# A change to a kernel

A Trainium2 kernel in raw Bass for eight cores. Each change is traced through the code before it is run; then its result is given, and at the end why.

## The inputs

From the reference program:

~~~python
D_MODEL = 1024
BATCH = 8
SEQ = 2048
DEPTH = 2
D_MIX = D_MODEL
HEAD_DIM = 64
D_CONV = D_MIX // 4
D_SGU = D_MIX // 4
SGU_HEADS = D_SGU // HEAD_DIM
D_SB = D_MIX - D_CONV - D_SGU
SB_HEADS = D_SB // HEAD_DIM
D_IN = 2 * D_CONV + 2 * D_SGU + 3 * D_SB
CONV_K = 31
CHUNK = 128
Q_BLOCK = 128
FFN_CONV_K = 3
D_FF = ((8 * D_MODEL // 3 + 127) // 128) * 128
EPS = 1e-6
def setup_inputs(seed: int = 0) -> dict:
    key = jax.random.key(seed)
    ks = jax.random.split(key, 20)
    f32 = jnp.float32
    def nrm(k, shape, scale):
        return jax.random.normal(k, shape, f32) * scale
    return {
        "x": nrm(ks[0], (BATCH, SEQ, D_MODEL), 1.0),
        "g_mix": 1.0 + nrm(ks[1], (DEPTH, D_MODEL), 0.02),
        "w_in": nrm(ks[2], (DEPTH, D_MODEL, D_IN), D_MODEL ** -0.5),
        "conv_w": nrm(ks[3], (DEPTH, CONV_K, D_CONV), CONV_K ** -0.5),
        "conv_b": nrm(ks[4], (DEPTH, D_CONV), 0.02),
        "conv_ln_g": 1.0 + nrm(ks[5], (DEPTH, D_CONV), 0.02),
        "conv_ln_b": nrm(ks[6], (DEPTH, D_CONV), 0.02),
        "sgu_ln_g": 1.0 + nrm(ks[7], (DEPTH, D_SGU), 0.02),
        "sgu_ln_b": nrm(ks[8], (DEPTH, D_SGU), 0.02),
        "sgu_w": nrm(ks[9], (DEPTH, SGU_HEADS, CHUNK, CHUNK), 0.5 * CHUNK ** -0.5),
        "sgu_b": 1.0 + nrm(ks[10], (DEPTH, SGU_HEADS, CHUNK), 0.02),
        "g_out": 1.0 + nrm(ks[11], (DEPTH, D_MIX), 0.02),
        "w_out": nrm(ks[12], (DEPTH, D_MIX, D_MODEL), D_MIX ** -0.5),
        "g_ffn": 1.0 + nrm(ks[13], (DEPTH, D_MODEL), 0.02),
        "w_up": nrm(ks[14], (DEPTH, D_MODEL, 2 * D_FF), D_MODEL ** -0.5),
        "ffn_conv_w": nrm(ks[15], (DEPTH, FFN_CONV_K, 2 * D_FF), FFN_CONV_K ** -0.5),
        "ffn_conv_b": nrm(ks[16], (DEPTH, 2 * D_FF), 0.02),
        "w_down": nrm(ks[17], (DEPTH, D_FF, D_MODEL), D_FF ** -0.5),
        "g_final": 1.0 + nrm(ks[18], (D_MODEL,), 0.02),
    }
~~~

## The kernel

This version passes the check below. Parts that the changes do not touch are left out, as marked.

~~~python
import contextlib
from dataclasses import dataclass
import numpy as np
import ml_dtypes
import concourse.bass as bass
import concourse.mybir as mybir
from concourse.bass_utils import run_bass_kernel_spmd
F32 = mybir.dt.float32
F32R = mybir.dt.float32r
F16 = mybir.dt.float16
BF16 = mybir.dt.bfloat16
AF = mybir.ActivationFunctionType
ALU = mybir.AluOpType
L = 2
S = 2048
D = 1024
DFF = 2816
NQ = 4 * L
EPS = 1e-6
NEG = -30000.0
U_MAX = 2.0 ** 60
PV_CW = 0
PV_CB = 62
PV_LG = 64
PV_LB = 66
PV_GO = 68
PV_GM = 76
PV_GF = 84
PV_GL = 92
PV_FW = 100
PV_FB = 232
PV_SG = 276
PV_SB = 278
NPV = 280
ZB, WB, AVB = 0, 2, 4
DENSE = (5, 6, 7)
NU, NL, NP, NA, NSQ = 4, 3, 2, 2, 3
NG = 4
NTAP = 62
WIN_COLS = ((256, 384, 0, 128), (512, 640, 768, 896), (1536, 1664, 1792, 1920), (2048, 2176, 2304, 2432),
            (1024, 1152, 1280, 1408))
@dataclass
class Slot:
    bank: int
    before: int
    full: int
    after: int
@dataclass
# ... lines 49 to 66 left out
class Plan:
    def __init__(self):
# ... lines 69 to 87 left out
        self.att_in = {}
        self.down = {}
        self.xl_of = {}
        self.late = []
        self.late_bank = None
        self.sum = None
    def flush_sum(self):
        if self.sum:
            self.add("sum", **self.sum)
        self.sum = None
    def flush(self):
        for kind, f in self.late:
            self.steps.append((kind, f))
        self.late = []
        self.late_bank = None
    def add(self, kind, **f):
        self.steps.append((kind, f))
# ... lines 105 to 115 left out
    def spare(self, bank):
        s = Slot(bank, self.free[bank], self.full[bank], self.free[bank] + 1)
        self.free[bank] += 1
        return s
    def hold(self):
        s = self.slot(False)
        self.held.add(s.bank)
        return s
    def take(self, kind, l, col):
        n, r = len(self.jobs), len(self.ring)
        if n in (3, 4):
            self.jobs.append(Job(n, 1, kind, l, col, None, None, True))
            return n
        prev = self.ring[r - 3] if r >= 3 else None
        self.jobs.append(Job(r % 3, r // 3 + 1, kind, l, col, prev, None, n < 3))
        self.ring.append(self.jobs[n])
        return n
    def square(self, kind, first, last, slot, **f):
        self.flush_sum()
        self.add(kind, sq=self.n_sq, **f)
        self.sum = dict(sq=self.n_sq, slot=slot, first=first, last=last)
        self.n_sq += 1
    def rs(self, row, slot, scale, done):
        self.flush_sum()
        self.add("rs", row=row, r=self.n_rs, prev=self.rs_done[row], slot=slot, sq=self.n_sq, scale=scale)
        self.rs_done[row] = done
        self.held.discard(slot.bank)
        self.n_rs += 1
        return self.n_rs
def norm_steps(p, q, which, source, slot=None):
    s = slot or p.hold()
    for m in range(8):
# ... lines 148 to 160 left out
def load_panel(p, q, kind):
    p.add("xload", q=q, what=kind, h=p.n_h, xst=p.n_xst)
    p.n_p1 += 1
    return ("landed", p.n_p1)
def norm_in_steps(p, q, src):
    yield from norm_steps(p, q, "mix", src)
def fin_steps(p):
    for n in range(3):
        yield from norm_steps(p, 4 + n, "fin", ("spare", n), p.spare(ZB + n % 2))
        if n == 0:
            p.add("xfload", q=6, n=2)
        yield
def win_steps(p, q):
# ... lines 174 to 178 left out
    for c in range(5):
        n = p.take("in", l, c)
        for i in range(4):
# ... lines 182 to 192 left out
            yield
def sgu_steps(p, q):
    p.add("sg0", q=q)
    yield
    p.add("sg1", q=q)
    yield
    p.add("sg2", q=q)
    yield
    ms = [p.slot(), p.slot()]
    p.add("sg3", q=q, slots=ms)
    p.add("sg4", q=q, slots=ms)
    yield
    s = p.hold()
    for c in range(2):
        p.square("sg5", c == 0, c == 1, s, q=q, c=c)
    yield
    r = p.rs(1, s, 1.0 / 256, ("ysgu", 2 * (q + 1)))
    yield
    p.add("sg7", q=q, r=r, wout=p.wout.get(q - 1))
    yield
def conv_steps(p, q, parts):
    for i in range(parts):
        p.add("conv", q=q, lo=NTAP * i // parts, hi=NTAP * (i + 1) // parts)
        yield
def conv_tail_steps(p, q):
    p.add("ct0", q=q, slot=p.slot())
    yield
    s = p.hold()
    for c in range(2):
        p.square("ct1", c == 0, c == 1, s, q=q, c=c)
    yield
    r = p.rs(1, s, 1.0 / 256, ("ct", 6 * q + 4))
    yield
    p.add("ct3", q=q, r=r)
    yield
    p.add("ct4", q=q)
    s = p.hold()
    for c in range(2):
        p.square("ct5", c == 0, c == 1, s, q=q, c=c)
    yield
    r = p.rs(1, s, 1.0 / 256, ("yconv", 2 * (q + 1)))
    yield
    p.add("ct6", q=q, r=r, wout=p.wout.get(q - 1))
    yield
def yc_steps(p, q):
    s = p.hold()
    for k in range(4):
        p.square("yc0", k == 0, k == 3, s, q=q, k=k)
    yield
    r = p.rs(1, s, 1.0 / 512, ("yatt", 4 * (q + 1)))
    yield
    p.add("yc2", q=q, r=r, wout=p.wout.get(q - 1))
    yield
# ... lines 246 to 255 left out
def ffn_up_steps(p, q):
    l = q // 4
    p.add("hfix", q=q)
    need = p.n_h
    batch = []
    for gg in range(11):
        n = p.take("up", l, gg)
        for pi in range(2):
            g = 2 * gg + pi
            for which in range(2):
                s = p.slot()
                p.jobs[n].last = s
                p.h_last = s
                p.add("up", q=q, g=g, which=which, pi=pi, job=n, slot=s, need=need, xl=p.n_xl)
                p.flush()
                p.late_bank = s.bank
                p.late = [("taps", dict(q=q, g=g, which=which, slot=s))]
                if which == 1:
                    batch.append(g)
                    if len(batch) == 2:
                        p.late.append(("silu", dict(q=q, gs=tuple(batch))))
                        for b in batch:
                            p.late.append(("mult", dict(q=q, g=b, down=p.down.get(q - 1) if b == 0 else None)))
                        batch = []
                yield 8
    p.flush()
def ffn_down_steps(p, q):
    l = q // 4
    p.down[q] = []
    final = q == NQ - 1
    p.xl_of[q] = []
    store = None
    if not final:
        p.add("xlload", q=q, m=0, n=p.n_xl, xst=q + 1)
    for m in range(8):
        n = p.take("down", l, m)
        s = p.slot()
        p.jobs[n].last = s
        p.down[q].append(s)
        k = p.n_xl
        p.add("down", q=q, m=m, job=n, slot=s, n=k, final=final)
        if not final:
            p.n_xl += 1
            if store is not None:
                p.add("xlstore", **store)
            if m < 7:
                p.add("xlload", q=q, m=m + 1, n=p.n_xl, xst=q + 1)
            store = dict(q=q, m=m, n=k, slot=s)
            p.xl_of[q].append(k)
        yield 22
    if not final:
        p.add("xlstore", **store)
def att_beats(p, q):
    J = q % 4
    tiles = []
    for hp in range(4):
        for kb in range(4 * J + 3, -1, -1):
            tiles.append(Tile(p.n_tile, hp, kb, 128 * max(0, kb - 4 * J), kb == 4 * J + 3, kb == 0, p.n_pair))
            p.n_tile += 1
        p.n_pair += 1
    n = len(tiles)
    need = p.att_in[q]
    def z(i):
        p.add("zu", q=q, t=tiles[i], need=need["kq"] if i == 0 else ())
        p.add("clamp", t=tiles[i])
    z(0)
    p.add("zl", t=tiles[0])
    z(1)
    for i in range(n):
        p.add("w", t=tiles[i])
        if i + 1 < n:
            p.add("zl", t=tiles[i + 1])
        if i + 2 < n:
            z(i + 2)
        p.add("a", t=tiles[i])
        if i:
            p.add("v", q=q, t=tiles[i - 1], need=need["v"] if i == 1 else ())
            if tiles[i - 1].last:
                p.add("ycev", q=q, t=tiles[i - 1])
        yield
    p.add("v", q=q, t=tiles[n - 1], need=())
    p.add("ycev", q=q, t=tiles[n - 1])
    yield
def run(gen):
    for _ in gen:
        pass
def chain(*gens):
    for g in gens:
        yield from g
def due(total, k, n):
    return total * (k + 1) // n - total * k // n
def make_plan():
    p = Plan()
    casts = iter([(0, i) for i in range(5, 26)] + [(1, i) for i in range(26)])
    att = [att_beats(p, q) for q in range(NQ)]
    left = [16 * (q % 4 + 1) + 1 for q in range(NQ)]
    ahead = [round(0.16 * n) if q else 0 for q, n in enumerate(left)]
    n_beat = [0]
    def cast_next(after=None):
        li = next(casts, None)
        if li is not None:
            p.add("cast", l=li[0], i=li[1], after=after)
    def beats(q, n):
        for _ in range(min(n, left[q]) if q < NQ else 0):
            next(att[q])
            left[q] -= 1
            n_beat[0] += 1
            if n_beat[0] % (2 if q == 1 else 3) == 0:
                cast_next()
            if left[q] == 0:
                run(att[q])
    p.add("setup", l=0, slot=p.slot())
    src = load_panel(p, 0, "in")
    run(norm_in_steps(p, 0, src))
    src = load_panel(p, 1, "in")
    p.add("keep")
    conv = conv_steps(p, 0, 31)
    for k, _ in enumerate(win_steps(p, 0)):
        if k >= 7:
            next(conv)
        if k % 4 == 3:
            cast_next(3 if k < 4 else 4 if k < 8 else 5 + k // 4 - 2)
    for q in range(NQ):
        more = q + 1 < NQ
        extra = chain(sgu_steps(p, q), conv, conv_tail_steps(p, q))
        n_extra = 20
        total = left[q]
        if more:
            share_a = round(total * (0.2 if q != 3 else 0))
            share_d = round(total * (0.42 if q != 3 else 0.5))
        else:
            share_a, share_d = 0, round(total * 0.42)
        if q == 0:
            nxt = norm_in_steps(p, 1, src)
            share_a = 5
            for k in range(n_extra):
                next(extra, None)
                if k >= 8:
                    next(nxt, None)
                beats(0, due(total - share_a, k, n_extra))
            run(extra)
            run(nxt)
        else:
            share_u = total - share_a - share_d
            ups = ffn_up_steps(p, q - 1)
            for k in range(44):
                next(ups)
                for _ in range(due(n_extra, k, 44)):
                    next(extra, None)
                if q == 1 and k % 4 == 0:
                    cast_next()
                if k == 4 and more:
                    src = load_panel(p, q + 1, "in")
                beats(q, due(share_u, k, 44))
            run(ups)
            run(extra)
            nxt = norm_in_steps(p, q + 1, src) if more else iter(())
            beats(q, 1)
            for k, _ in enumerate(ffn_down_steps(p, q - 1)):
                for _ in range(2):
                    next(nxt, None)
                beats(q, due(share_d - 1, k, 8))
            run(nxt)
        src = load_panel(p, q, "re")
        yc = yc_steps(p, q)
        conv = iter(())
        if more:
            conv = conv_steps(p, q + 1, 31)
            for k, _ in enumerate(win_steps(p, q + 1)):
                if k >= 7:
                    next(conv)
                if 8 <= k < 15:
                    beats(q, due(share_a, k - 8, 7))
                if k == 7 and q == 3 or k == 14:
                    beats(q, left[q])
                if k > 15:
                    next(yc, None)
                if q == 3 and k == 5:
                    p.add("setup", l=1, slot=p.slot())
                if q == 0 and k in (5, 13):
                    cast_next()
        beats(q, left[q])
        run(yc)
        p.wout[q] = []
        if not more:
            for n in range(2):
                p.add("xfload", q=4 + n, n=n)
        nf = norm_steps(p, q, "ffn", ("wout", p.wout[q]))
        for k, _ in enumerate(wout_steps(p, q)):
            next(conv, None)
            if k:
                next(nf)
                beats(q + 1, due(ahead[q + 1] if more else 0, k, 9))
        next(nf)
        next(conv, None)
        next(nf)
        if more:
            beats(q + 1, due(ahead[q + 1], 8, 9))
        run(nf)
        if more:
            p.add("xst", q=q, slots=p.wout[q])
            p.n_xst += 1
    fin = fin_steps(p)
    for k, _ in enumerate(ffn_up_steps(p, NQ - 1)):
        if k % 15 >= 4:
            next(fin, None)
    for _ in ffn_down_steps(p, NQ - 1):
        next(fin, None)
    run(fin)
    run(norm_steps(p, NQ - 1, "fin", ("down", p.down[NQ - 1])))
    return p
def build():
    nc = bass.Bass("TRN2", target_bir_lowering=False)
    x_d = nc.dram_tensor("x", [4, 128, 8, 512], F32, kind="ExternalInput").ap()
    w_in_d = nc.dram_tensor("w_in", [L, 5, 128, 4096], F32, kind="ExternalInput").ap()
    w_out_d = nc.dram_tensor("w_out", [L, 2, 128, 4096], F32, kind="ExternalInput").ap()
    w_up_d = nc.dram_tensor("w_up", [L, 11, 128, 4096], F32, kind="ExternalInput").ap()
    w_down_d = nc.dram_tensor("w_down", [L, 8, 128, 2816], F32, kind="ExternalInput").ap()
    sgu_w_d = nc.dram_tensor("sgu_w", [L, 128, 4, 128], F32, kind="ExternalInput").ap()
    pvec_d = nc.dram_tensor("pvec", [L, 128, NPV], F32, kind="ExternalInput").ap()
    bs_d = nc.dram_tensor("bs", [L, 128, 2, 128], F32, kind="ExternalInput").ap()
    cb_d = nc.dram_tensor("cbf", [128, 256], BF16, kind="ExternalInput").ap()
    ch_d = nc.dram_tensor("cf16", [128, 256], F16, kind="ExternalInput").ap()
    cf_d = nc.dram_tensor("cf32", [128, 256], F32, kind="ExternalInput").ap()
    out_d = nc.dram_tensor("out", [4, 128, 8, 512], F32, kind="ExternalOutput").ap()
    xs_d = nc.dram_tensor("xs", [4, 128, 8, 512], F32, kind="Internal").ap()
    s_in_d = nc.dram_tensor("s_in", [L, 5, 128, 4096], BF16, kind="Internal").ap()
    s_out_d = nc.dram_tensor("s_out", [L, 2, 128, 4096], BF16, kind="Internal").ap()
    s_up_d = nc.dram_tensor("s_up", [L, 11, 128, 4096], BF16, kind="Internal").ap()
    s_down_d = nc.dram_tensor("s_down", [L, 8, 128, 2816], BF16, kind="Internal").ap()
    def weights(kind, l, i):
        if kind == "in":
            return w_in_d[l, i], s_in_d[l, i], i
        if kind == "out":
            return w_out_d[l, i], s_out_d[l, i], 5 + i
        if kind == "up":
            return w_up_d[l, i], s_up_d[l, i], 7 + i
        return w_down_d[l, i], s_down_d[l, i], 18 + i
    ALL_TILES = [("in", i) for i in range(5)] + [("out", i) for i in range(2)] + [("up", i) for i in range(11)] + [
        ("down", i) for i in range(8)]
    plan = make_plan()
    jobs = plan.jobs
    off = [16512]
    def alloc(name, shape, dt, at=None):
        size = int(np.prod(shape[1:])) * (4 if dt in (F32, F32R) else 2)
        size = (size + 31) // 32 * 32
        o = off[0] if at is None else at
        if at is None:
            off[0] += size
        assert o + size <= 229344, (name, o, size)
        return nc.alloc_sbuf_tensor_at(name, list(shape), dt, offset=o)
    cbf = alloc("cbf_sb", [128, 256], BF16)
    cf16 = alloc("cf16_sb", [128, 256], F16)
# ... lines 509 to 528 left out
    at = [alloc("at%d" % i, [128, 2, 512], BF16) for i in range(NA)]
    gv = [alloc("gv%d" % i, [128, 2, 512], F32) for i in range(NG)]
    halo = alloc("halo", [128, 2, 22, 2], F32)
    hfix = alloc("hfix", [128, 2, 22, 2], F32)
# ... lines 533 to 535 left out
    rs = [alloc("rs%d" % i, [128, 512], F32) for i in range(2)]
    yc = alloc("yc", [128, 4, 512], F32)
    vg_at = off[0]
    vg = alloc("vg", [128, 4, 256], F32)
# ... lines 540 to 547 left out
    triR = cf16[:, 128:256]
    ones32 = cf32[:, 0:128]
    triu = cf32[:, 128:256]
    ps = nc.alloc_psum_tensor("ps", [128, 4096], F32)
    def bank(b):
        return ps[:, 512 * b:512 * b + 512]
    def banks2(b, c0):
        return ps[:, 512 * b:512 * b + 1024].rearrange("p (h c) -> p h c", h=2)[:, :, c0:512]
    def xl(q, n):
        return gv[(22 * q + 18 + n % 2) % NG][:, 0, :]
    def wview(n):
        job = jobs[n]
        if job.kind == "down":
            return wb[job.place][:, 0:2816].rearrange("p (g c) -> p g c", g=22)
        return (wb[job.place][:, :] if job.place < 3 else wa[job.place - 3]).rearrange("p (k c) -> p k c", k=8)
    es = contextlib.ExitStack()
    def sem(name):
        return es.enter_context(nc.semaphore(name))
    with es:
        bank_full = [sem("bank_full%d" % b) for b in range(8)]
        bank_free = [sem("bank_free%d" % b) for b in range(8)]
        w_landed = [sem("w_landed%d" % i) for i in range(3)]
        first_landed = [sem("first_landed%d" % i) for i in range(5)]
        kept = [sem("kept%d" % i) for i in range(5)]
        cast_done = [sem("cast_done%d" % i) for i in range(26)]
        const_landed = [sem("const_landed%d" % i) for i in range(3)]
        pvec_landed = [sem("pvec_landed%d" % i) for i in range(2)]
        par_landed = [sem("par_landed%d" % i) for i in range(2)]
        setup_done = sem("setup_done")
        x_landed = sem("x_landed")
        x_stored = sem("x_stored")
        xl_landed = [sem("xl_landed%d" % i) for i in range(2)]
        xl_stored = [sem("xl_stored%d" % i) for i in range(2)]
        out_stored = sem("out_stored")
        xf_landed = [sem("xf_landed%d" % i) for i in range(3)]
# ... lines 583 to 612 left out
        silu_done = sem("silu_done")
        mul_done = sem("mul_done")
        block = es.enter_context(nc.Block())
        reader = {"h": h_ready, "fin": fin_done, "ct": ct_done, "yconv": yconv_done, "ysgu": ysgu_done,
                  "yatt": yatt_done}
        def wait_drained(eng, slots):
            most = {}
            for s in slots:
                most[s.bank] = max(most.get(s.bank, 0), s.after)
            for b, v in most.items():
                eng.wait_ge(bank_free[b], v)
        def wait_filled(eng, slots):
            most = {}
            for s in slots:
                most[s.bank] = max(most.get(s.bank, 0), s.full)
            for b, v in most.items():
                eng.wait_ge(bank_full[b], v)
        def pv(q, col):
            return pvecs[q // 4][:, col:col + 1]
        @block.tensor
        def _(pe):
            def take(s):
                if s.before:
                    pe.wait_ge(bank_free[s.bank], s.before)
            def weights_in(n):
                job = jobs[n]
                if job.direct:
                    pe.wait_ge(first_landed[job.col], 16)
                else:
                    pe.wait_ge(w_landed[job.place], 16 * (job.fills - 1))
            def setup(f):
                if f["l"] == 0:
                    for i in range(3):
                        pe.wait_ge(const_landed[i], 16)
                s = f["slot"]
                take(s)
                pe.wait_ge(setup_done, (5, 9)[f["l"]])
                for hd in range(4):
                    c, hh = hd // 2, hd % 2
                    ins = pe.matmul(bank(s.bank)[64 * hh:64 * hh + 64, 128 * c:128 * c + 128], lhsT=ones32[:, 0:64],
                                    rhs=wtmp[:, hd, :], start=True, stop=True, skip_group_check=True)
                ins.then_inc(bank_full[s.bank], 1)
            def add_square(f):
                s, n = f["slot"], f["sq"]
                if f["first"]:
                    take(s)
                pe.wait_ge(sq_ready, n + 1)
                pe.matmul(bank(s.bank), lhsT=onesR[:, :], rhs=sqr[n % NSQ][:, :], start=f["first"],
                          stop=f["last"]).then_inc(sq_used, 1)
# ... lines 662 to 686 left out
            def ct0(f):
                s = f["slot"]
                pe.wait_ge(conv_tap, NTAP * (f["q"] + 1))
                take(s)
                for c in range(2):
                    ins = pe.matmul(bank(s.bank), lhsT=ones32, rhs=acc[:, c, :], start=(c == 0), stop=(c == 1))
                ins.then_inc(bank_full[s.bank], 1)
# ... lines 694 to 749 left out
            def wout(f):
# ... lines 751 to 760 left out
                ins.then_inc(bank_full[s.bank], 1)
            def up(f):
                s = f["slot"]
                wv = wview(f["job"])
# ... lines 765 to 775 left out
                ins.then_inc(bank_full[s.bank], 1)
            def down(f):
                s = f["slot"]
                wv = wview(f["job"])
                weights_in(f["job"])
                pe.wait_ge(mul_done, 22 * (f["q"] + 1))
                take(s)
                for g in range(22):
                    ins = pe.matmul(bank(s.bank), lhsT=wv[:, g, :], rhs=actb[:, g, :], start=(g == 0), stop=(g == 21))
                ins.then_inc(bank_full[s.bank], 1)
# ... lines 786 to 791 left out
        def _(act):
            steps = [0]
            def mark(ins):
                ins.then_inc(act_step, 1)
                steps[0] += 1
                return steps[0]
            def setup(f):
                if f["l"] == 0:
                    for i in range(2):
                        act.wait_ge(pvec_landed[i], 16)
            def square_of(src, n):
                if n >= NSQ:
                    act.wait_ge(sq_used, n - NSQ + 1)
                act.activation(out=sqr[n % NSQ][:, :], in_=src, func=AF.Square).then_inc(sq_ready, 1)
            def normsq(f):
                kind, what = f["source"]
# ... lines 808 to 827 left out
            def win(f):
                q, c, i, s = f["q"], f["c"], f["i"], f["slot"]
                J = q % 4
# ... lines 831 to 858 left out
            def ct1(f):
                act.wait_ge(ct_done, 6 * f["q"] + f["c"] + 1)
                square_of(acc[:, f["c"], :], f["sq"])
            def ct4(f):
                q = f["q"]
                act.wait_ge(ct_done, 6 * q + 4)
                for c in range(2):
                    act.activation(out=acc[:, c, :], in_=acc[:, c, :], func=AF.Silu, scale=pv(q, PV_LG + c),
                                   bias=pv(q, PV_LB + c)).then_inc(ct_done, 1)
            def ct5(f):
                act.wait_ge(ct_done, 6 * f["q"] + 5 + f["c"])
                square_of(acc[:, f["c"], :], f["sq"])
            def sg1(f):
                q = f["q"]
                act.wait_ge(var_done, 4 * (q + 1))
                var = sgst[:, 24:32].rearrange("p (j two) -> p j two", two=2)[:, :, 1]
                k = mark(act.activation(out=sgst[:, 32:36], in_=var, func=AF.Ln, bias=EPS))
                act.wait_ge(act_step, k)
                act.activation(out=sgst[:, 32:36], in_=sgst[:, 32:36], func=AF.Exp, scale=-0.5).then_inc(vrs_done, 1)
            def sg5(f):
                act.wait_ge(yb_done, 2 * f["q"] + f["c"] + 1)
                square_of(ug[:, f["c"], :], f["sq"])
            def yc0(f):
                act.wait_ge(yc_done, 4 * f["q"] + f["k"] + 1)
                square_of(yc[:, f["k"], :], f["sq"])
            def zu(f):
                t = f["t"]
                if t.n >= NU:
                    act.wait_ge(a_done, t.n - NU + 1)
                act.wait_ge(z_full, t.n + 1)
                act.activation(out=u[t.n % NU][:, :, t.c0:512], in_=banks2(ZB, t.c0), func=AF.Exp,
                               scale=0.125).then_inc(u_raw, 1)
            def zl(f):
                t = f["t"]
                if t.n >= NL:
                    act.wait_ge(ws_full, t.n - NL + 2)
                act.wait_ge(u_ok, t.n + 1)
                act.activation(out=lt[t.n % NL][:, :, t.c0:512], in_=u[t.n % NU][:, :, t.c0:512], func=AF.Ln,
                               bias=1.0).then_inc(l_done, 1)
            def w(f):
                t = f["t"]
                if t.n >= NP:
                    act.wait_ge(a_done, t.n - NP + 1)
                act.wait_ge(ws_full, t.n + 1)
                act.activation(out=pt[t.n % NP][:, :, t.c0:512], in_=banks2(WB, t.c0), func=AF.Exp,
                               scale=-1.0).then_inc(p_done, 1)
            def ycev(f):
                t, q = f["t"], f["q"]
                act.wait_ge(av_done, t.n + 1)
                if t.hp == 0 and q:
                    act.wait_ge(yatt_done, 4 * q)
                act.activation(out=yc[:, t.hp, :], in_=bank(AVB), func=AF.Copy).then_inc(yc_done, 1)
            def up(f):
                q, g, which, s = f["q"], f["g"], f["which"], f["slot"]
                n = 22 * q + g
                ch = g + 22 * which
                if n >= NG:
                    act.wait_ge(mul_done, n - NG + 1)
                if g == 0 and which == 0:
                    act.wait_ge(hfix_done, q + 1)
                if q and g < 2 and which == 0:
                    act.wait_ge(xl_stored[g], 16 * (f["xl"] // 2))
                act.wait_ge(bank_full[s.bank], s.full)
                act.activation(out=halo[:, which, g, :], in_=bank(s.bank)[:, 510:512],
                               func=AF.Copy).then_inc(t0_done, 1)
                act.activation(out=gv[n % NG][:, which, :], in_=bank(s.bank), func=AF.Identity,
                               scale=pv(q, PV_FW + 3 * ch + 2), bias=pv(q, PV_FB + ch)).then_inc(t0_done, 1)
            def silu(f):
                for g in f["gs"]:
                    n = 22 * f["q"] + g
                    act.wait_ge(tap_done, 5 * n + 5)
                    act.activation(out=gv[n % NG][:, 0, :], in_=gv[n % NG][:, 0, :],
                                   func=AF.Silu).then_inc(silu_done, 1)
            do = {"setup": setup, "normsq": normsq, "rs": rs_row, "win": win, "ct1": ct1, "ct4": ct4, "ct5": ct5, "sg1": sg1,
                  "sg5": sg5, "yc0": yc0, "zu": zu, "zl": zl, "w": w, "ycev": ycev, "up": up, "silu": silu}
            for kind, f in plan.steps:
                if kind in do:
                    do[kind](f)
        @block.vector
        def _(dve):
            steps = [0]
            def mark(ins):
                ins.then_inc(dve_step, 1)
                steps[0] += 1
                return steps[0]
            def setup(f):
                l = f["l"]
                if l == 0:
                    dve.wait_ge(const_landed[2], 16)
                    dve.tensor_copy(out=onesR[:, :], in_=ones32).then_inc(setup_done, 1)
                    for i in range(2):
                        dve.wait_ge(pvec_landed[i], 16)
                        dve.tensor_scalar_mul(out=pvecs[i][:, PV_CW:PV_CW + 62], in0=pvecs[i][:, PV_CW:PV_CW + 62],
                                              scalar1=0.5).then_inc(setup_done, 1)
                for i in range(2):
                    dve.wait_ge(par_landed[i], 16 * (l + 1))
                n = (3, 7)[l]
                dve.tensor_tensor(out=wtmp[:, :, :], in0=wtmp[:, :, :], in1=bass.AP(cf32, 128, [[256, 128], [0, 4], [1, 128]]),
                                  op=ALU.mult).then_inc(setup_done, 1)
                dve.wait_ge(setup_done, n + 1)
                dve.tensor_copy(out=wsT[:, :, :], in_=wtmp[:, :, :]).then_inc(setup_done, 1)
                s = f["slot"]
                dve.wait_ge(bank_full[s.bank], s.full)
                for c in range(2):
                    dve.scalar_tensor_tensor(out=bsb[:, c, :], in0=bank(s.bank)[:, 128 * c:128 * c + 128],
                                             scalar=pvecs[l][:, PV_SB + c:PV_SB + c + 1], in1=bsb[:, c, :],
                                             op0=ALU.mult, op1=ALU.add).then_inc(setup_done, 1)
                dve.wait_ge(setup_done, n + 4)
                dve.engine_nop().then_inc(bank_free[s.bank], 1)
            def hmul(f):
                col = PV_GM if f["which"] == "mix" else PV_GF
                dve.wait_ge(rs_ready, f["r"])
                if f["last"] is not None:
                    dve.wait_ge(bank_full[f["last"].bank], f["last"].full)
                for m in range(8):
                    dve.scalar_tensor_tensor(out=h[:, m, :], in0=xp[:, m, :], scalar=pv(f["q"], col + m),
                                             in1=rs[0][:, :], op0=ALU.mult,
                                             op1=ALU.mult).then_inc(h_ready, 1)
            def finmul(f):
                dve.wait_ge(rs_ready, f["r"])
                kind, what = f["source"]
                buf = xf[what % 2] if kind == "spare" else xp
                for m in range(8):
                    dve.scalar_tensor_tensor(out=buf[:, m, :], in0=buf[:, m, :], scalar=pv(f["q"], PV_GL + m),
                                             in1=rs[0][:, :], op0=ALU.mult,
                                             op1=ALU.mult).then_inc(fin_done, 1)
            rolled = [0]
            def hcroll(f):
                q = f["q"]
                if q:
                    dve.wait_ge(conv_tap, NTAP * q)
                if q % 4 == 0:
                    rolled[0] = mark(dve.memset(hc[:, :, 0:30], 0.0))
                else:
                    rolled[0] = mark(dve.tensor_copy(out=hc[:, :, 0:30], in_=hc[:, :, 512:542]))
            val_slots = [None, None]
            def win(f):
                q, c, i, s = f["q"], f["c"], f["i"], f["slot"]
                J = q % 4
# ... lines 998 to 1004 left out
                elif c == 2:
                    dve.wait_ge(bank_full[s.bank], s.full)
                    dve.tensor_copy(out=kT[:, i, 512 * J:512 * J + 512],
                                    in_=bank(s.bank)).then_inc(bank_free[s.bank], 1)
            def conv(f):
                q = f["q"]
                if f["lo"] == 0:
# ... lines 1012 to 1022 left out
            def ct0(f):
                q, s = f["q"], f["slot"]
                dve.wait_ge(bank_full[s.bank], s.full)
                dve.wait_ge(conv_tap, NTAP * (q + 1))
                for c in range(2):
                    dve.scalar_tensor_tensor(out=acc[:, c, :], in0=bank(s.bank), scalar=-1.0 / 256, in1=acc[:, c, :],
                                             op0=ALU.mult, op1=ALU.add).then_inc(ct_done, 1)
                dve.wait_ge(ct_done, 6 * q + 2)
                dve.engine_nop().then_inc(bank_free[s.bank], 1)
            def ct3(f):
                dve.wait_ge(rs_ready, f["r"])
                for c in range(2):
                    dve.tensor_tensor(out=acc[:, c, :], in0=acc[:, c, :], in1=rs[1][:, :],
                                      op=ALU.mult).then_inc(ct_done, 1)
            def after_wout(f):
                if f["wout"] is not None:
                    wait_filled(dve, f["wout"])
            def ct6(f):
                q, r = f["q"], f["r"]
                after_wout(f)
                dve.wait_ge(ct_done, 6 * (q + 1))
                dve.wait_ge(rs_ready, r)
                for c in range(2):
                    dve.scalar_tensor_tensor(out=yT[:, c, :], in0=acc[:, c, :], scalar=pv(q, PV_GO + c),
                                             in1=rs[1][:, :], op0=ALU.mult, op1=ALU.mult).then_inc(yconv_done, 1)
            def sg0(f):
                q = f["q"]
                dve.wait_ge(gelu_done, q + 1)
                for j in range(4):
                    k = mark(dve.bn_stats(out=sgst[:, 6 * j:6 * j + 6], in_=vg[:, j, :]))
                for j in range(4):
                    dve.wait_ge(dve_step, k - 3 + j)
                    dve.bn_aggr(out=sgst[:, 24 + 2 * j:26 + 2 * j], in_=sgst[:, 6 * j:6 * j + 6]).then_inc(var_done, 1)
            def sg2(f):
                q = f["q"]
                dve.wait_ge(vrs_done, q + 1)
                for j in range(4):
                    dve.tensor_scalar(out=vn[:, j, :], in0=vg[:, j, :], scalar1=sgst[:, 24 + 2 * j:25 + 2 * j],
                                      scalar2=sgst[:, 32 + j:33 + j], op0=ALU.subtract,
                                      op1=ALU.mult).then_inc(vn_done, 1)
# ... lines 1063 to 1078 left out
            def sg7(f):
                q, r = f["q"], f["r"]
                after_wout(f)
                dve.wait_ge(rs_ready, r)
                for c in range(2):
                    dve.scalar_tensor_tensor(out=yT[:, 2 + c, :], in0=ug[:, c, :], scalar=pv(q, PV_GO + 2 + c),
                                             in1=rs[1][:, :], op0=ALU.mult, op1=ALU.mult).then_inc(ysgu_done, 1)
            def yc2(f):
                q, r = f["q"], f["r"]
                after_wout(f)
                dve.wait_ge(rs_ready, r)
                for k in range(4):
                    dve.scalar_tensor_tensor(out=yT[:, 4 + k, :], in0=yc[:, k, :], scalar=pv(q, PV_GO + 4 + k),
                                             in1=rs[1][:, :], op0=ALU.mult, op1=ALU.mult).then_inc(yatt_done, 1)
            def a(f):
                t = f["t"]
                if t.n >= NA:
                    dve.wait_ge(av_done, t.n - NA + 1)
                dve.wait_ge(p_done, t.n + 1)
                dve.tensor_tensor(out=at[t.n % NA][:, :, t.c0:512], in0=u[t.n % NU][:, :, t.c0:512],
                                  in1=pt[t.n % NP][:, :, t.c0:512], op=ALU.mult).then_inc(a_done, 1)
            def wout(f):
                s, m = f["slot"], f["m"]
                dve.wait_ge(x_landed, 16 * f["xre"])
                dve.wait_ge(bank_full[s.bank], s.full)
                dve.tensor_tensor(out=xp[:, m, :], in0=bank(s.bank), in1=xp[:, m, :],
                                  op=ALU.add).then_inc(bank_free[s.bank], 1)
            def hfix_row(f):
# ... lines 1107 to 1110 left out
                if q % 4 == 0:
                    dve.memset(hfix[:, :, :, :], 0.0).then_inc(hfix_done, 1)
                    return
                w = pvecs[q // 4][:, PV_FW:PV_FW + 132].rearrange("p (w g k) -> p w g k", w=2, k=3)
                k = mark(dve.tensor_tensor(out=hfix[:, :, :, 0], in0=halo[:, :, :, 0], in1=w[:, :, :, 0], op=ALU.mult))
# ... lines 1116 to 1120 left out
            def taps(f):
                q, g, which, s = f["q"], f["g"], f["which"], f["slot"]
                n = 22 * q + g
                ch = g + 22 * which
                dst = gv[n % NG]
                dve.wait_ge(t0_done, 2 * (44 * q + 2 * g + which) + 2)
                dve.scalar_tensor_tensor(out=dst[:, which, 1:512], in0=bank(s.bank)[:, 0:511],
                                         scalar=pv(q, PV_FW + 3 * ch + 1), in1=dst[:, which, 1:512], op0=ALU.mult,
                                         op1=ALU.add).then_inc(tap_done, 1)
                dve.wait_ge(tap_done, 5 * n + 2 * which + 1)
                dve.scalar_tensor_tensor(out=dst[:, which, 2:512], in0=bank(s.bank)[:, 0:510],
                                         scalar=pv(q, PV_FW + 3 * ch), in1=dst[:, which, 2:512], op0=ALU.mult,
                                         op1=ALU.add).then_inc(tap_done, 1)
                dve.wait_ge(tap_done, 5 * n + 2 * which + 2)
                if which:
                    if g == 0:
                        dve.wait_ge(hfix_done, q + 1)
                    dve.tensor_tensor(out=dst[:, :, 0:2], in0=dst[:, :, 0:2], in1=hfix[:, :, g, :],
                                      op=ALU.add).then_inc(tap_done, 1)
                dve.engine_nop().then_inc(bank_free[s.bank], 1)
            def down(f):
                s, m, n = f["slot"], f["m"], f["n"]
                dve.wait_ge(bank_full[s.bank], s.full)
                if f["final"]:
                    dst = xp[:, m, :]
                else:
                    dst = xl(f["q"], n)
                    dve.wait_ge(xl_landed[n % 2], 16 * (n // 2 + 1))
                dve.tensor_tensor(out=dst, in0=bank(s.bank), in1=dst, op=ALU.add).then_inc(bank_free[s.bank], 1)
            do = {"setup": setup, "hmul": hmul, "finmul": finmul, "hcroll": hcroll, "win": win, "conv": conv,
                  "ct0": ct0, "ct3": ct3, "ct6": ct6, "sg0": sg0, "sg2": sg2, "sg4": sg4, "sg7": sg7, "yc2": yc2,
                  "a": a, "wout": wout, "hfix": hfix_row, "taps": taps, "down": down}
            for kind, f in plan.steps:
                if kind in do:
                    do[kind](f)
        @block.gpsimd
        def _(pool):
            def cast(l, i):
                src, dst, n = weights(ALL_TILES[i][0], l, ALL_TILES[i][1])
                pool.dma_start(out=dst, in_=src).then_inc(cast_done[n], 16)
            def setup(f):
                if f["l"] == 0:
                    for i in range(5):
                        if i == 1:
                            pool.wait_ge(x_landed, 16)
                        dst = wb[i][:, :] if i < 3 else wa[i - 3]
                        pool.dma_start(out=dst, in_=w_in_d[0, i]).then_inc(first_landed[i], 16)
            def cast_step(f):
                if f["after"] in (3, 4):
                    pool.wait_ge(first_landed[f["after"]], 16)
                elif f["after"] is not None:
                    pool.wait_ge(cast_done[f["after"]], 16)
                cast(f["l"], f["i"])
            def clamp(f):
                t = f["t"]
                pool.wait_ge(u_raw, t.n + 1)
                ap = u[t.n % NU][:, :, t.c0:512]
                pool.tensor_scalar(out=ap, in0=ap, scalar1=U_MAX, scalar2=0.0, op0=ALU.min,
                                   op1=ALU.max).then_inc(u_ok, 1)
            def mult(f):
                n = 22 * f["q"] + f["g"]
                if n == 0:
                    for i in (3, 4):
                        pool.wait_ge(kept[i], 16)
                pool.wait_ge(silu_done, n + 1)
                pool.wait_ge(tap_done, 5 * n + 5)
                if f["down"]:
                    wait_filled(pool, f["down"])
                pool.tensor_tensor(out=actb[:, f["g"], :], in0=gv[n % NG][:, 0, :], in1=gv[n % NG][:, 1, :],
                                   op=ALU.mult).then_inc(mul_done, 1)
            do = {"setup": setup, "cast": cast_step, "clamp": clamp, "mult": mult}
            for kind, f in plan.steps:
                if kind in do:
                    do[kind](f)
        @block.sync
        def _(sp):
            issued = [0]
            def issue_up_to(n):
                while issued[0] <= min(n, len(jobs) - 1):
                    job = jobs[issued[0]]
                    if job.direct:
                        issued[0] += 1
                        continue
                    _, src, i = weights(job.kind, job.l, job.col)
                    if job.prev is not None:
                        sp.wait_ge(bank_full[job.prev.last.bank], job.prev.last.full)
                        if job.prev.direct:
                            sp.wait_ge(kept[job.prev.col], 16)
                    if job.kind == "in" and job.l == 0:
                        sp.wait_ge(kept[i], 16)
                    else:
                        sp.wait_ge(cast_done[i], 16 * (job.l if job.kind == "in" else job.l + 1))
                    cols = 2816 if job.kind == "down" else 4096
                    sp.dma_start(out=wb[job.place][:, 0:cols], in_=src).then_inc(w_landed[job.place], 16)
                    issued[0] += 1
            def setup(f):
                l = f["l"]
                if l == 0:
                    sp.dma_start(out=cf32[:, :], in_=cf_d).then_inc(const_landed[2], 16)
                    sp.dma_start(out=cbf[:, :], in_=cb_d).then_inc(const_landed[0], 16)
                    sp.dma_start(out=cf16[:, :], in_=ch_d).then_inc(const_landed[1], 16)
                    for i in range(2):
                        sp.dma_start(out=pvecs[i][:, :], in_=pvec_d[i]).then_inc(pvec_landed[i], 16)
                else:
                    sp.wait_ge(ysgu_done, 8)
                sp.dma_start(out=wtmp[:, :, :], in_=sgu_w_d[l]).then_inc(par_landed[0], 16)
                sp.dma_start(out=bsb[:, :, :], in_=bs_d[l]).then_inc(par_landed[1], 16)
            def keep(f):
                for i in range(5):
                    sp.wait_ge(first_landed[i], 16)
                    src = wb[i][:, :] if i < 3 else wa[i - 3]
                    sp.dma_start(out=s_in_d[0, i], in_=src).then_inc(kept[i], 16)
            def down_stored(q):
                for i in range(2):
                    last = max(k for k in plan.xl_of[q] if k % 2 == i)
                    sp.wait_ge(xl_stored[i], 16 * (last // 2 + 1))
            def xfload(f):
                q, n = f["q"], f["n"]
                sp.wait_ge(yatt_done, 4 * NQ)
                if n == 2:
                    sp.wait_ge(xf_stored[0], 16)
                down_stored(q)
                sp.dma_start(out=xf[n % 2][:, :, :], in_=xs_d[q % 4]).then_inc(xf_landed[n], 16)
            def xload(f):
# ... lines 1245 to 1249 left out
                if q >= 4:
                    down_stored(q - 4)
                src = x_d[q] if q < 4 else xs_d[q % 4]
                sp.dma_start(out=xp[:, :, :], in_=src).then_inc(x_landed, 16)
            def xst(f):
                wait_drained(sp, f["slots"])
                sp.dma_start(out=xs_d[f["q"] % 4], in_=xp[:, :, :]).then_inc(x_stored, 16)
            def xlload(f):
                n = f["n"]
                sp.wait_ge(x_stored, 16 * f["xst"])
                sp.wait_ge(mul_done, 22 * f["q"] + 20)
                if n >= 2:
                    sp.wait_ge(xl_stored[n % 2], 16 * (n // 2))
                sp.dma_start(out=xl(f["q"], n), in_=xs_d[f["q"] % 4][:, f["m"], :]).then_inc(xl_landed[n % 2], 16)
            def xlstore(f):
                n, s = f["n"], f["slot"]
                sp.wait_ge(bank_free[s.bank], s.after)
                sp.dma_start(out=xs_d[f["q"] % 4][:, f["m"], :], in_=xl(f["q"], n)).then_inc(xl_stored[n % 2], 16)
            def fst(f):
                sp.wait_ge(fin_done, 8 * f["n"])
                kind, what = f["source"]
                if kind == "spare":
                    sp.dma_start(out=out_d[f["q"] % 4], in_=xf[what % 2][:, :, :]).then_inc(xf_stored[what % 2], 16)
                else:
                    sp.dma_start(out=out_d[f["q"] % 4], in_=xp[:, :, :]).then_inc(out_stored, 16)
# ... lines 1275 to 1284 left out
            for i in range(2):
                sp.wait_ge(xl_stored[i], 16 * ((plan.n_xl + 1 - i) // 2))
    return nc
def host_pack(inputs):
    def f(name):
        return np.ascontiguousarray(np.asarray(inputs[name], dtype=np.float32))
    def columns(a, n):
        return a.reshape(n, 128).T
    def tile_of(w, cols):
        k = w.shape[0] // 128
        return w[:, cols].reshape(k, 128, len(cols)).transpose(1, 0, 2).reshape(128, k * len(cols))
    pvec = np.zeros((L, 128, NPV), np.float32)
    w_in, w_out, w_up, w_down = f("w_in"), f("w_out"), f("w_up"), f("w_down")
# ... lines 1298 to 1338 left out
_CACHE = {}
# ... lines 1340 to 1354 left out
~~~

## The check

Each version is built for the chip and then run in the instruction-level simulator with its race detector on. The run must end, and the outputs must be finite and agree with the reference within bounds. A version can fail by a data race, a semaphore race, a deadlock, NaN or inf, wrong values, a read of memory that it has not written, or a refusal by the build. The simulator fills memory that was never written with NaN and refuses most reads of bytes that still belong to an earlier tile.

## Change 1, to the kernel above

~~~diff
--- before.py
+++ after.py
@@ -36,6 +36,8 @@
 DENSE = (5, 6, 7)
 NU, NL, NP, NA, NSQ = 4, 3, 2, 2, 3
 NG = 4
+SHARE = (dict(out=0.2, down=0.0, up=0.6, inp=0.2), dict(out=0.14, down=0.26, up=0.4, inp=0.2),
+         dict(out=0.14, down=0.3, up=0.5, inp=0.06), dict(out=0.14, down=0.3, up=0.56, inp=0.0))
 NTAP = 62
 WIN_COLS = ((256, 384, 0, 128), (512, 640, 768, 896), (1536, 1664, 1792, 1920), (2048, 2176, 2304, 2432),
             (1024, 1152, 1280, 1408))
@@ -349,7 +351,12 @@
     casts = iter([(0, i) for i in range(5, 26)] + [(1, i) for i in range(26)])
     att = [att_beats(p, q) for q in range(NQ)]
     left = [16 * (q % 4 + 1) + 1 for q in range(NQ)]
-    ahead = [round(0.16 * n) if q else 0 for q, n in enumerate(left)]
+    total = list(left)
+    def share(q, stage):
+        if q >= NQ or q == 0:
+            return 5 if q == 0 and stage == "inp" else 0
+        part = SHARE[0 if q == 1 else 3 if q == NQ - 1 else 2 if q == 3 else 1][stage]
+        return round(total[q] * part)
     n_beat = [0]
     def cast_next(after=None):
         li = next(casts, None)
@@ -375,49 +382,49 @@
             next(conv)
         if k % 4 == 3:
             cast_next(3 if k < 4 else 4 if k < 8 else 5 + k // 4 - 2)
+    extra = chain(sgu_steps(p, 0), conv, conv_tail_steps(p, 0))
+    nxt = norm_in_steps(p, 1, src)
+    n_extra = 20
+    for k in range(n_extra):
+        next(extra, None)
+        if k >= 8:
+            next(nxt, None)
+        beats(0, due(total[0] - share(0, "inp"), k, n_extra))
+    run(extra)
+    run(nxt)
     for q in range(NQ):
         more = q + 1 < NQ
-        extra = chain(sgu_steps(p, q), conv, conv_tail_steps(p, q))
-        n_extra = 20
-        total = left[q]
-        if more:
-            share_a = round(total * (0.2 if q != 3 else 0))
-            share_d = round(total * (0.42 if q != 3 else 0.5))
-        else:
-            share_a, share_d = 0, round(total * 0.42)
-        if q == 0:
-            nxt = norm_in_steps(p, 1, src)
-            share_a = 5
-            for k in range(n_extra):
-                next(extra, None)
-                if k >= 8:
-                    next(nxt, None)
-                beats(0, due(total - share_a, k, n_extra))
-            run(extra)
-            run(nxt)
-        else:
-            share_u = total - share_a - share_d
+        yc = yc_steps(p, q)
+        if q:
+            n_up = share(q, "up")
             ups = ffn_up_steps(p, q - 1)
             for k in range(44):
                 next(ups)
-                for _ in range(due(n_extra, k, 44)):
-                    next(extra, None)
-                if q == 1 and k % 4 == 0:
-                    cast_next()
+                if q == 1:
+                    for _ in range(due(n_extra, k, 44)):
+                        next(extra, None)
+                    if k % 4 == 0:
+                        cast_next()
                 if k == 4 and more:
                     src = load_panel(p, q + 1, "in")
-                beats(q, due(share_u, k, 44))
+                    nxt = norm_in_steps(p, q + 1, src)
+                if more and 37 <= k < 42:
+                    next(nxt)
+                    if k > 37:
+                        next(nxt)
+                if more:
+                    beats(q, due(n_up, k, 44))
+                elif k < 38:
+                    beats(q, due(n_up, k, 38))
+                else:
+                    beats(q, left[q])
+                    next(yc, None)
             run(ups)
-            run(extra)
-            nxt = norm_in_steps(p, q + 1, src) if more else iter(())
-            beats(q, 1)
-            for k, _ in enumerate(ffn_down_steps(p, q - 1)):
-                for _ in range(2):
-                    next(nxt, None)
-                beats(q, due(share_d - 1, k, 8))
-            run(nxt)
+            if q == 1:
+                run(extra)
+            if more:
+                run(nxt)
         src = load_panel(p, q, "re")
-        yc = yc_steps(p, q)
         conv = iter(())
         if more:
             conv = conv_steps(p, q + 1, 31)
@@ -425,7 +432,7 @@
                 if k >= 7:
                     next(conv)
                 if 8 <= k < 15:
-                    beats(q, due(share_a, k - 8, 7))
+                    beats(q, due(share(q, "inp"), k - 8, 7))
                 if k == 7 and q == 3 or k == 14:
                     beats(q, left[q])
                 if k > 15:
@@ -445,16 +452,26 @@
             next(conv, None)
             if k:
                 next(nf)
-                beats(q + 1, due(ahead[q + 1] if more else 0, k, 9))
+                beats(q + 1, due(share(q + 1, "out"), k, 9))
         next(nf)
         next(conv, None)
         next(nf)
         if more:
-            beats(q + 1, due(ahead[q + 1], 8, 9))
+            beats(q + 1, due(share(q + 1, "out"), 8, 9))
         run(nf)
         if more:
             p.add("xst", q=q, slots=p.wout[q])
             p.n_xst += 1
+            extra = chain(sgu_steps(p, q + 1), conv, conv_tail_steps(p, q + 1))
+        if q:
+            n_down = share(q + 1, "down")
+            for k, _ in enumerate(ffn_down_steps(p, q - 1)):
+                if more:
+                    for _ in range(due(n_extra, k, 8)):
+                        next(extra, None)
+                    beats(q + 1, due(n_down, k, 8))
+            if more:
+                run(extra)
     fin = fin_steps(p)
     for k, _ in enumerate(ffn_up_steps(p, NQ - 1)):
         if k % 15 >= 4:
@@ -554,7 +571,7 @@
     def banks2(b, c0):
         return ps[:, 512 * b:512 * b + 1024].rearrange("p (h c) -> p h c", h=2)[:, :, c0:512]
     def xl(q, n):
-        return gv[(22 * q + 18 + n % 2) % NG][:, 0, :]
+        return gv[(22 * q + 20 + n % 2) % NG][:, 0, :]
     def wview(n):
         job = jobs[n]
         if job.kind == "down":
@@ -569,7 +586,7 @@
         w_landed = [sem("w_landed%d" % i) for i in range(3)]
         first_landed = [sem("first_landed%d" % i) for i in range(5)]
         kept = [sem("kept%d" % i) for i in range(5)]
-        cast_done = [sem("cast_done%d" % i) for i in range(26)]
+        cast_done = [sem("cast_done%d" % i) for i in range(52)]
         const_landed = [sem("const_landed%d" % i) for i in range(3)]
         pvec_landed = [sem("pvec_landed%d" % i) for i in range(2)]
         par_landed = [sem("par_landed%d" % i) for i in range(2)]
@@ -916,8 +933,8 @@
                     act.wait_ge(mul_done, n - NG + 1)
                 if g == 0 and which == 0:
                     act.wait_ge(hfix_done, q + 1)
-                if q and g < 2 and which == 0:
-                    act.wait_ge(xl_stored[g], 16 * (f["xl"] // 2))
+                if q and 2 <= g < 4 and which == 0:
+                    act.wait_ge(xl_stored[g - 2], 16 * (f["xl"] // 2))
                 act.wait_ge(bank_full[s.bank], s.full)
                 act.activation(out=halo[:, which, g, :], in_=bank(s.bank)[:, 510:512],
                                func=AF.Copy).then_inc(t0_done, 1)
@@ -1157,7 +1174,7 @@
         def _(pool):
             def cast(l, i):
                 src, dst, n = weights(ALL_TILES[i][0], l, ALL_TILES[i][1])
-                pool.dma_start(out=dst, in_=src).then_inc(cast_done[n], 16)
+                pool.dma_start(out=dst, in_=src).then_inc(cast_done[26 * l + n], 16)
             def setup(f):
                 if f["l"] == 0:
                     for i in range(5):
@@ -1209,7 +1226,7 @@
                     if job.kind == "in" and job.l == 0:
                         sp.wait_ge(kept[i], 16)
                     else:
-                        sp.wait_ge(cast_done[i], 16 * (job.l if job.kind == "in" else job.l + 1))
+                        sp.wait_ge(cast_done[26 * job.l + i], 16)
                     cols = 2816 if job.kind == "down" else 4096
                     sp.dma_start(out=wb[job.place][:, 0:cols], in_=src).then_inc(w_landed[job.place], 16)
                     issued[0] += 1
@@ -1257,7 +1274,7 @@
             def xlload(f):
                 n = f["n"]
                 sp.wait_ge(x_stored, 16 * f["xst"])
-                sp.wait_ge(mul_done, 22 * f["q"] + 20)
+                sp.wait_ge(mul_done, 22 * f["q"] + 22)
                 if n >= 2:
                     sp.wait_ge(xl_stored[n % 2], 16 * (n // 2))
                 sp.dma_start(out=xl(f["q"], n), in_=xs_d[f["q"] % 4][:, f["m"], :]).then_inc(xl_landed[n % 2], 16)
~~~

### Trace

1. Hunks in order.
 - `SHARE`: a table of beat fractions.
 - `ahead` becomes `total` and `share(q, stage)`.
 - The panel 0 sgu/conv work and the panel 1 norm move before the loop.
 - `ffn_up_steps(p, q-1)` now carries the norm of panel q+1 at k = 37..41, and sgu/conv work only at q = 1. For q = 7 it also carries yc from k = 38.
 - `wout` beats use `share(q+1, "out")`.
 - `ffn_down_steps(p, q-1)` moves after `wout` and `xst` of panel q, and carries the sgu/conv tail of q+1.
 - `xl` moves from gv slots +18/+19 to +20/+21. The ACT guard moves from g 0,1 to g 2,3. The `xlload` wait goes from 22q+20 to 22q+22.
 - `cast_done` grows to 52 semaphores, indexed `26 * l + n`.

2. Does `xl` collide with gv? `xl(q, n)` is `gv[(22*q+20+n%2)%NG]`. For q=0 that is slots 0 and 1, used by g=20 and g=21. `xlload` waits `mul_done >= 22`, so every multiply of q=0, the last reader of those slots, has finished. The next panel's g=0,1 are n=22,23, slots 2 and 3. g=2,3 are n=24,25, slots 0 and 1, which is where the guard now stands. For q=3: xl at 86,87 gives slots 2,3; q=4's g=2,3 are n=90,91, slots 2,3. These match.

3. Is the guard's value right? `f["xl"]` is `p.n_xl`, which is 8q when `ups(q)` is planned, because down(q-1) now ends iteration q and ups(q) begins iteration q+1. The wait is 16·4q on `xl_stored[g-2]`, all stores of that parity. At q=1 it is 64, and four stores of each parity precede it. The guard sits at `which == 0`, before either half of the slot is written.

4. `actb` now lives through win and wout. Its next writer is mult of q at g=0, which has `down=p.down.get(q-1)` and does `wait_filled(pool, f["down"])`. down(q-1) is planned before ups(q), so the list is complete. PE's `down` waits `mul_done >= 22*(q+1)`. `xf` is already used beside ups(7), which writes `actb`, so the two cannot share bytes.

5. Does the norm of q+1 overwrite `h` while ups(q-1) still reads it? Nine `next(nxt)` calls fall in k = 37..41 (1+2·4). norm_steps is partly left out; its loop runs over eight squares, and the wout loop also takes unguarded nexts before its `run(nf)`. If the eight squares and the rs fill nine steps, `hmul` falls in `run(nxt)`, after `run(ups)`. Then `f["last"]` can name the last up slot, and `dve.wait_ge(bank_full[...])` orders it behind PE's last read. The Trainium skill states that matmuls complete in program order. The exact yields are unseen, so this stays a small risk.

6. Banks: at q=1 two holds overlap. Extra calls made by the end of trip k are 20(k+1)//44. Seven sgu steps and about nine remaining conv steps make ct0 the 17th call (k=37) and the ct1 hold the 18th (k=39). Its rs is the 19th, at k=41. The norm holds from k=37 to k=41. So up 40 and up 41 have one dense bank of 5,6,7, which may be `late_bank`. On the engines that is not a cycle: PE waits `bank_free`, DVE's pending taps supply it, and taps need only ACT's earlier `up`. `slot` is left out, so how it chooses here cannot be read.

7. `x_stored`: `xst(q)` may be in flight when SP reaches `xlload(q-1)`, whose wait is 16q. Could increments of the newer DMA meet that wait early? `load_panel(q+1, "in")` at k=4 carries `xst=p.n_xst`, which is q, and xp may not be reloaded before it is stored. xload's wait lines are partly left out, but with that wait SP has already observed 16q, so the later wait is met beforehand. For q=7 there is no `xst`, and 112 is exact.

8. xs rows: `xload` of panel 4 at iteration 3 does `down_stored(0)`; down(0) is planned in iteration 1. `xfload` of 4 and 5 needs down of 4 and 5, iterations 5 and 6. The load of panel 6 is in `fin_steps`, after down(6) in iteration 7. SP meets each store earlier in its own order. xl pieces read `xs[(q-1)%4]`, a different panel from the one `xst(q)` writes.

9. yT and sgu: sg7 and ct6 of q+1 read `p.wout.get(q)` when they run, after wout(q) has filled the list, and `after_wout` waits for it. For q=1 the extras run in iteration 1's ups, before wout(1). conv(q+2) starts in the next win, after `run(extra)`. Setup l=1 waits `ysgu_done >= 8`; sgu(3) is now in iteration 2, and sgu(4) follows wout(3), after setup.

10. Attention: beats of q+1 start in wout(q), after win(q+1). `beats(q, left[q])` at k=14, or k=7 for q=3, still finishes attention before v of the next panel ends and before the layer change writes kT. For q=7: out 9, down 20, up 36 spread over k<38, the remainder at k=38 before the first `next(yc)`. Tile numbers follow in order, since att(q) ends before att(q+1) starts.

11. Casts: could SP wait on one that Pool reaches only later? Initial win gives 5 (i=5..9), beats(0) give 4 from 12 beats, and iteration 0's win gives 1+2, so i≤16. wout(0) carries 7 beats of panel 1, casting at 18,20,22,24, so i≤20 before ups(0) needs 7..17. In ups(0), 11 plus 10 more finish layer 0 and begin layer 1, while down(0) is now even later. Each index has one increment of 16, so `wait_ge(..., 16)` is exact; earlier two casts could share a semaphore. The printed list plus 30 left-out lines leaves the count below the 256 on the core, of which some are reserved.

12. Order of jobs: `take` numbers follow plan order up, in, out, down, and SP issues in that order. `down` on DVE waits `xl_landed`, and SP's `xlload(m+1)` follows `xlstore(m-1)`; both point backward in the plan. DVE's interleaved sgu/ct work depends on ACT and PE steps that also precede it. No forward dependency appears. The driving loop of SP is not printed.

13. Weighing: nothing printed fails. The riskiest new access is the xl reuse of gv slots across the longer gap, closed by `sp.wait_ge(mul_done, 22 * f["q"] + 22)` and `act.wait_ge(xl_stored[g - 2], ...)`. The remaining doubts are the unseen `slot` under two holds and the norm's yield count. The forecast is a pass.

Verdict before the run: it passes the check (chance of passing: 80 in 100).

### Result

The version passed the check.

## Why change 1 passed

A near version failed with a semaphore race:

~~~text
SemaphoreRace: SP (I-26071) waits for semaphore $147 cast_done18 >= 16, which can be met by Pool (I-24776) (incremented it to 16) and also by Pool (I-24924) (incremented it to 32): on hardware the wait may pass after either.
~~~

From that version to this one:

~~~diff
--- before.py
+++ after.py
@@ -587,5 +587,5 @@
         first_landed = [sem("first_landed%d" % i) for i in range(5)]
         kept = [sem("kept%d" % i) for i in range(5)]
-        cast_done = [sem("cast_done%d" % i) for i in range(26)]
+        cast_done = [sem("cast_done%d" % i) for i in range(52)]
         const_landed = [sem("const_landed%d" % i) for i in range(3)]
         pvec_landed = [sem("pvec_landed%d" % i) for i in range(2)]
@@ -1175,5 +1175,5 @@
             def cast(l, i):
                 src, dst, n = weights(ALL_TILES[i][0], l, ALL_TILES[i][1])
-                pool.dma_start(out=dst, in_=src).then_inc(cast_done[n], 16)
+                pool.dma_start(out=dst, in_=src).then_inc(cast_done[26 * l + n], 16)
             def setup(f):
                 if f["l"] == 0:
@@ -1227,5 +1227,5 @@
                         sp.wait_ge(kept[i], 16)
                     else:
-                        sp.wait_ge(cast_done[i], 16 * (job.l if job.kind == "in" else job.l + 1))
+                        sp.wait_ge(cast_done[26 * job.l + i], 16)
                     cols = 2816 if job.kind == "down" else 4096
                     sp.dma_start(out=wb[job.place][:, 0:cols], in_=src).then_inc(w_landed[job.place], 16)
~~~

The place most likely to break is the weight loads of `down(0)`, now planned after `wout(1)`.

Counting casts: 5 in the first `win`, 4 beside the panel 0 work, 3 in iteration 0's `win`, 4 in `wout(0)`, and 11 + 10 in `ups(0)` make 37. The last six beats of panel 1 (45 to 50) add three, and the 40th cast is layer 1, index 18, at `k` 14 of panel 2's `win` at the latest. SP's load of the first `down` tile waits for its ring predecessor, the last column of panel 2's `win`.

So with 26 shared semaphores both casts increment `cast_done18`, and nothing orders the second increment behind SP's `>= 16` wait or behind the first increment. The message reports that the wait can be met by I-24776 (to 16) and also by I-24924 (to 32). `cast_done[26 * l + n]` and `wait_ge(cast_done[26 * job.l + i], 16)` leave one increment per semaphore.

The rule comes from the message. The DMA page adds that two DMAs in flight on one semaphore can fill each other's count.

In the passing kernel before the change, sharing passed the check: only 37 casts were planned by the end of `down(0)`. Pool's 40th then likely stood behind PE's use of that load, through later `clamp` steps.

On a chip. No chip run of this version is shown, and a pass in the simulator leaves that open.

The trace in hindsight. In step 10 "out 9" is the share, not the beats laid: the `wout` loop skips `k` 0, so one of the nine is left as the remainder at `k` 38. Step 11 decided it: "Each index has one increment of 16" is the closing fact, and its 16 + 11 + 10 = 37 casts recounts. It stopped there, before the three casts in panel 2's `win` that reach layer 1, index 18, and step 13 ranked the gv reuse as riskier.

Steps 5 and 6 rested on left-out lines (`norm_steps`, `slot`), step 7 on part of `xload`, and step 11's semaphore total on unprinted names. The pass settles those doubts for the simulator. Step 4's `actb` reasoning rests partly on unprinted allocations.

To carry over. When a change moves a consumer later past a producer that reuses one DMA semaphore for two rounds, count whether the second round's issue is still ordered behind the first round's wait or behind the increments which that wait counts; otherwise give each round its own semaphore.
